# A change to a kernel

A Trainium2 kernel in raw Bass. Each change is traced through the code before it is run; then its result is given, and at the end why.

## The inputs

From the reference program:

~~~python
D_MODEL = 1024
BATCH = 1
SEQ = 1024
DEPTH = 2
DEC_BATCH = 8
DEC_SEQ = 4
PAST_LEN = 2048
PAGE_SIZE = 128
N_A_LAYERS = DEPTH // 2
N_B_LAYERS = DEPTH - N_A_LAYERS
GLA_HEADS = 4
GLA_DK = D_MODEL // (2 * GLA_HEADS)
GLA_DV = D_MODEL // GLA_HEADS
GLA_QK = GLA_HEADS * GLA_DK
GLA_VD = GLA_HEADS * GLA_DV
GLA_GATE_RANK = 16
GLA_GATE_TAU = 16.0
GLA_CHUNK = 64
GLA_SPLITS = (GLA_QK, 2 * GLA_QK, 2 * GLA_QK + GLA_VD, 2 * GLA_QK + 2 * GLA_VD)
GLA_IN = 2 * GLA_QK + 2 * GLA_VD + GLA_GATE_RANK
ATT_HEAD_DIM = 64
ATT_HEADS = D_MODEL // ATT_HEAD_DIM
ATT_KV_HEADS = max(1, ATT_HEADS // 8)
ATT_GROUP = ATT_HEADS // ATT_KV_HEADS
D_ATT = ATT_HEADS * ATT_HEAD_DIM
KV_W = ATT_KV_HEADS * ATT_HEAD_DIM
WINDOW = 128
WIN_BUF = min(WINDOW, PAST_LEN)
N_BUCKETS = 32
MAX_DISTANCE = 128
D_FF = 2816
CONV_W = 3
EPS = 1e-6
kernel_name = 'yoco_gla_swa_sink_convffn_step'
_drawn_inputs = setup_inputs
def setup_inputs(seed: int = 0) -> dict:
    key = jax.random.key(seed)
    keys = list(jax.random.split(key, 32))
    def nrm(shape, scale):
        return scale * jax.random.normal(keys.pop(), shape, jnp.float32)
    def gain(shape):
        return 1.0 + 0.05 * jax.random.normal(keys.pop(), shape, jnp.float32)
    out = {}
    out['x_prompt'] = nrm((BATCH, SEQ, D_MODEL), 1.0)
    out['x_sample'] = nrm((DEC_BATCH, DEC_SEQ, D_MODEL), 1.0)
    out['state_gla'] = nrm((N_A_LAYERS, DEC_BATCH, GLA_HEADS, GLA_DK, GLA_DV), 0.5)
    out['cache_conv'] = nrm((DEPTH, DEC_BATCH, CONV_W - 1, D_FF), 1.0)
    out['cache_k_win'] = nrm((DEC_BATCH, WIN_BUF, ATT_KV_HEADS, ATT_HEAD_DIM), 1.0)
    out['cache_v_win'] = nrm((DEC_BATCH, WIN_BUF, ATT_KV_HEADS, ATT_HEAD_DIM), 1.0)
    out['g_mix_pre'] = gain((DEPTH, D_MODEL))
    out['g_mix_post'] = gain((DEPTH, D_MODEL))
    out['g_ffn_pre'] = gain((DEPTH, D_MODEL))
    out['g_ffn_post'] = gain((DEPTH, D_MODEL))
    out['w_in_a'] = nrm((N_A_LAYERS, D_MODEL, GLA_IN), D_MODEL ** -0.5)
    out['w_gate_up'] = nrm((N_A_LAYERS, GLA_GATE_RANK, GLA_QK), GLA_GATE_RANK ** -0.5)
    out['b_gate'] = nrm((N_A_LAYERS, GLA_QK), 0.1)
    out['g_gla_out'] = gain((N_A_LAYERS, GLA_DV))
    out['w_out_a'] = nrm((N_A_LAYERS, GLA_VD, D_MODEL), GLA_VD ** -0.5)
    out['g_kv'] = gain((D_MODEL,))
    out['w_kv'] = nrm((D_MODEL, 2 * KV_W), D_MODEL ** -0.5)
    out['rel_bias'] = nrm((N_BUCKETS, ATT_HEADS), 0.5)
    out['w_q_b'] = nrm((N_B_LAYERS, D_MODEL, D_ATT), D_MODEL ** -0.5)
    out['sinks'] = nrm((N_B_LAYERS, ATT_HEADS), 0.5)
    out['w_o_b'] = nrm((N_B_LAYERS, D_ATT, D_MODEL), D_ATT ** -0.5)
    out['w_up'] = nrm((DEPTH, D_MODEL, 2 * D_FF), D_MODEL ** -0.5)
    out['conv_w'] = nrm((DEPTH, CONV_W, D_FF), CONV_W ** -0.5)
    out['conv_b'] = nrm((DEPTH, D_FF), 0.02)
    out['w_down'] = nrm((DEPTH, D_FF, D_MODEL), D_FF ** -0.5)
    return out
def setup_inputs(seed=0):
    import zlib
    import numpy as np
    out = dict(_drawn_inputs(seed))
    spreads = {}
    factors = {'sinks': 8.0, 'conv_b': 3.24}
    for name, (base, spread) in spreads.items():
        noise = np.random.default_rng([zlib.crc32(name.encode()), seed]).standard_normal(out[name].shape)
        drawn = base * np.exp(spread * noise) if base else spread * noise
        out[name] = __import__('jax').numpy.asarray(drawn.astype(out[name].dtype))
    for name, factor in factors.items():
        out[name] = (out[name] * factor).astype(out[name].dtype)
    return out
~~~

## The kernel

This version passes the check below. Parts that the changes do not touch are left out, as marked.

~~~python
import math
from contextlib import ExitStack
import numpy as np
import concourse.bass as bass
from concourse import mybir
fp32 = mybir.dt.float32
fp32r = mybir.dt.float32r
bf16 = mybir.dt.bfloat16
ALU = mybir.AluOpType
ACT = mybir.ActivationFunctionType
AX = mybir.AxisListType
P = 128
D = 1024
KT = D // P
# ... lines 15 to 23 left out
LEVELS = (64, 32, 16, 8)
# ... lines 25 to 52 left out
HB = HP // WIN
# ... lines 54 to 57 left out
KH = KT // 2
KV_TILE = 13
def weight_order():
# ... lines 61 to 64 left out
    def gla_row(what, h, t=0):
        b = W_M0 + 2 + HW * h
        if what in "qk":
            return (W_M0, W_M0 + 1)["qk".index(what)] if h == 0 else b - HW + (4, 6)["qk".index(what)]
        return {"v": b + t, "r": b + 2 + t, "o": b + (7 if h < H - 1 else 4) + t}[what]
    def ffn_tile(f, t):
# ... lines 71 to 73 left out
        if (f, t) == (1, KV_TILE):
# ... lines 75 to 111 left out
        X, p = divmod(q, 8)
        put(("aq", X, p), W_M1 + HW * (p // 4) + p % 4)
    def att_downs(k):
        X, d = divmod(k, 4)
# ... lines 116 to 137 left out
def build(nc, wall, xT, gains, ffnpar, wgate, state, kcT, vc, ck, cv, onehot, masks, smask, bmask,
          scanm, ident_in, bmask4, smask4, table, sinks,
          yT, gla_p, gla_s, conv_new, kwin_p, kwin_s, vwin_p, vwin_s):
    h_dram = [nc.dram_tensor(f"h_scratch{X}", [P, KT, HALF[X][1]], fp32, kind="Internal").ap() for X in range(2)]
    r_dram = nc.dram_tensor("bias_scratch", [NQ * P * RL], fp32, kind="Internal").ap()
# ... lines 143 to 146 left out
    with ctx:
        base = nc.sbuf_base
        at = [((base if isinstance(base, int) else base()) + 31) // 32 * 32]
        def place(name, shape, dt=fp32, offset=None):
            size = math.prod(shape[1:]) * (2 if dt == bf16 else 4)
            size = (size + 31) // 32 * 32
            off = at[0] if offset is None else offset
            if offset is None:
# ... lines 155 to 158 left out
        WX = [HALF[X][1] for X in range(2)]
        WM = WX[1]
        U_ = WM * 4
        AH = [place(f"act_hi{X}", [P, KT, WX[X]], fp32r) for X in range(2)]
        AL = [place(f"act_lo{X}", [P, KT, WX[X]], fp32r) for X in range(2)]
        ACC = [place(f"acc{X}", [P, KT, WX[X]]) for X in range(2)]
        NM_AT = at[0]
        NM = [place("normed0", [P, KH, WX[0]], offset=NM_AT), place("normed1", [P, KH, WX[1]])]
# ... lines 167 to 219 left out
        SS = place("scores", [P, 2, 2, NBW])
# ... lines 221 to 264 left out
        e_sq, e_f, e_ss, e_ms, e_rs, e_n, e_h, st_lo = (
            sem("edge_" + x) for x in ("squares", "folded", "summed", "logs", "rstd", "norm", "hi", "lo"))
# ... lines 267 to 270 left out
        nm_done, ah_done, al_done = sem("pre_norm_done"), sem("act_hi_done"), sem("act_lo_done")
# ... lines 272 to 279 left out
        lv_d, lv_e, lv_qk, lv_pe, lv_m, lv_a = (sem(f"level_{x}") for x in ("diff", "exp", "qk", "scores", "masked", "added"))
# ... lines 281 to 287 left out
        fp_in, u0_set, pre = sem("ffn_par_in"), sem("u_zeroed"), sem("prefix_copied")
# ... lines 289 to 297 left out
        sn, sk, sf, sa, es, rc, sc = (sem("att_" + x) for x in ("sinks_negated", "sink", "scores", "biased", "exp", "rden", "scaled"))
        tf, te, of, xh, xl = (sem("att_" + x) for x in ("pt", "pt_copied", "o", "hi", "lo"))
        xsn, xsf, xsa, xsb, xmx, xex, xrc, xsc, xtf, xte, xof, xoh, xol = (
            sem("samp_" + x) for x in ("scores_new", "scores", "biased", "masked", "max", "exp", "rden", "scaled", "pt", "pt_copied", "o", "hi", "lo"))
# ... lines 302 to 311 left out
        PASSES = [(0, 1)] + [(i, X) for i in range(1, 4) for X in range(2)] + [(4, 0)]
        NORMS = tally([(i, kind, X) for i, X in PASSES for kind in (("pre",), ("post", "pre"), ("post", "kv"), ("post", "pre"), ("post",))[i]])
        ACTS = tally([(i, kind, X) for i, X in PASSES for kind in (("pre",), ("pre",), ("kv", "mix"), ("pre",), ())[i]])
        POSTS = tally([(i, X) for i, X in PASSES if i])
        POST_G = {1: G_MIX_POST, 2: G_FFN_POST, 3: G_MIX_POST + 8, 4: G_FFN_POST + 8}
        PRE_G = {(0, "pre"): G_MIX_PRE, (1, "pre"): G_FFN_PRE, (2, "kv"): G_KV, (2, "mix"): G_MIX_PRE + 8,
                 (3, "pre"): G_FFN_PRE + 8}
# ... lines 319 to 347 left out
        def w_rest(dve, b):
            if b < NW:
                dve.wait_ge(w_hi, b + 1)
                nc.vector.tensor_tensor(WL[:, b % RING], WR[:, b % RAW], WH[:, b % RING].bitcast(fp32),
                                        ALU.subtract).then_inc(w_lo, 1)
# ... lines 353 to 356 left out
        def project(pe, X, b, c, bank, full, ks=range(KT)):
            o, n = CHUNKS[X][c]
            s = b % RING
            for k in ks:
                wh, wl = WH[:, s, k * P:(k + 1) * P], WL[:, s, k * P:(k + 1) * P]
                for w, a, first in ((wl, AH, True), (wh, AL, False), (wh, AH, False)):
                    last = nc.tensor.matmul(PS[:, bank, 0:n], w, a[X][:, k, o:o + n],
                                            start=(k == 0 and first), stop=(k == KT - 1 and w is wh and a is AH))
            if ks[-1] == KT - 1:
                last.then_inc(full, 1)
        FIRST, SECOND, ALL = range(0, KH), range(KH, KT), range(KT)
        def down_units(X, group=None):
# ... lines 369 to 392 left out
        def part(m):
            return slice(m * KH, (m + 1) * KH)
        def act_square(act, i, kind, X, m):
            n = NORMS[i, kind, X]
            if m:
                act.wait_ge(ps_done, 2 * n - 1)
            if kind == "post":
                act.wait_ge(dn_add, DN[LAST[i, X]] + (m + 1) * KH * len(CHUNKS[X]))
                prior = {(1, 0): (0, "pre", 1), (1, 1): (1, "pre", 0), (2, 0): (1, "pre", 1), (2, 1): (2, "mix", 0),
                         (3, 0): (2, "mix", 1), (3, 1): (3, "pre", 0), (4, 0): (3, "pre", 1)}[i, X]
                if m == 0:
                    act.wait_ge(al_done, 2 * ACTS[prior])
# ... lines 405 to 409 left out
            nc.scalar.activation(NM[X][:], ACC[X][:, part(m)], ACT.Square).then_inc(sq_done, 1)
        def dve_fold(dve, i, kind, X, m):
            n = NORMS[i, kind, X]
            x = NM[X]
# ... lines 414 to 423 left out
        def pe_sum(pe, i, kind, X, bank):
            n = NORMS[i, kind, X]
# ... lines 426 to 429 left out
        def act_rstd(act, i, kind, X, bank):
            n = NORMS[i, kind, X]
# ... lines 432 to 435 left out
        def pair(y):
            return slice(2 * y, 2 * y + 2)
        def act_h_load(act, i, X, y):
# ... lines 439 to 445 left out
            for c, a, b, o in SEGS[X]:
                src = xT[c, :, pair(y), a:b] if i == 1 else h_dram[X][:, pair(y), o:o + b - a]
                act.dma_start(NM[X][:, pair(y % 2), o:o + b - a], src).then_inc(h_in[y % 2], 16)
# ... lines 449 to 456 left out
        def dve_residual(dve, i, X, y):
# ... lines 458 to 460 left out
            a = ACC[X][:, pair(y)]
            nc.vector.tensor_tensor(a, a, NM[X][:, pair(y % 2)], ALU.add).then_inc(ha_done, 1)
        def dve_norm(dve, i, kind, X, m, z):
            a = ACTS[i, kind, X]
            dve.wait_ge(rs_done, NORMS[i, "kv" if kind == "mix" else kind, X])
            if m:
                dve.wait_ge(al_done, 2 * a - 1)
            elif kind == "mix":
                dve.wait_ge(al_done, 2 * a - 2)
            for n in (2 * z, 2 * z + 1):
                last = nc.vector.scalar_tensor_tensor(NM[X][:, n], ACC[X][:, m * KH + n], col(PRE_G[i, kind] + m * KH + n),
                                                      RS[X][:], ALU.mult, ALU.mult)
            if z:
                last.then_inc(nm_done, 1)
        def act_hi(act, i, kind, X, m):
            a = ACTS[i, kind, X]
            if kind == "mix":
# ... lines 478 to 489 stand in the diff
            if name[:2] == "sq":
                act_square(act, i, "post", X, int(name[2]))
            elif name == "root":
                act_rstd(act, i, "post", X, bank)
            elif name[0] == "h" and name[1] != "i":
                act_h_load(act, i, X, int(name[1]))
            elif name[:2] == "Sq":
                act_square(act, i, next_kind(i), X, int(name[2]))
                if name == "Sq0" and i:
                    act_h_store(act, i, X)
            elif name == "Root":
                act_rstd(act, i, next_kind(i), X, bank)
            elif name[:2] == "hi":
                act_hi(act, i, next_kind(i), X, int(name[2]))
        def dve_step(dve, i, X, name):
            k = int(name[1])
            if name[0] == "f":
                dve_fold(dve, i, "post", X, k)
            elif name[0] == "s":
                dve_scale(dve, i, X, k)
            elif name[0] == "a":
                dve_residual(dve, i, X, k)
            elif name[0] == "F":
# ... lines 513 to 518 stand in the diff
            elif name == "Sum":
                pe_sum(pe, i, next_kind(i), X, bank)
        TURNS = 2 * H
        LV = (4, 0, 1, 2, 3)
# ... lines 523 to 532 stand in the diff
            X, h = divmod(u, H)
            return [(X, 1 - X, name) for name in table[X].get((place_, h), ())]
        def levels_of(buf, L):
            v = buf[:, 0:HP].rearrange("p (n s) -> p n s", s=2 * L)
            return v[:, :, 0:L], v[:, :, L:2 * L], v[:, :, L - 1:L]
        def pe_gla(pe):
            pe.wait_ge(w_lo, BLK["glr", 0] + 1)
            pe.wait_ge(rb_row, 1)
            for y in range(4):
                pe.wait_ge(st_lo, y + 1)
                project(pe, 0, BLK["glr", 0], 0, 0, glr_full, range(2 * y, 2 * y + 2))
# ... lines 544 to 549 left out
            def query(u, ks):
                X = u // H
                pe.wait_ge(w_lo, BLK["q", u] + 1)
                for c in range(len(CHUNKS[X])):
                    project(pe, X, BLK["q", u], c, 4 + c, qk_full, ks)
            def key(u, ks):
                X = u // H
                pe.wait_ge(w_lo, BLK["k", u] + 1)
                for c in range(len(CHUNKS[X])):
                    if X and ks is not SECOND:
                        pe.wait_ge(qk_ev, QK["q", u, c])
                    project(pe, X, BLK["k", u], c, (5, 4 + c)[X], qk_full, ks)
            def value(u, t, ks):
                X = u // H
                pe.wait_ge(w_lo, BLK["v", u, t] + 1)
                for c in range(len(CHUNKS[X])):
                    project(pe, X, BLK["v", u, t], c, 2 * t + c, v_full_, ks)
# ... lines 567 to 572 left out
            def turn(u):
                X, h = divmod(u, H)
                more = u + 1 < TURNS
                def outgate(t, ks):
                    pe.wait_ge(w_lo, BLK["r", u, t] + 1)
                    for c in range(len(CHUNKS[X])):
                        if t and X:
                            pe.wait_ge(r_ev, VR[u, 0, c])
                        project(pe, X, BLK["r", u, t], c, 4 + (c if X else t), r_full, ks)
# ... lines 582 to 661 left out
                outgate(0, FIRST)
# ... lines 663 to 666 left out
                outgate(1, FIRST)
# ... lines 668 to 670 left out
                if more:
                    pe.wait_ge(r_ev, VR[u, (u + 1) // H, last_c])
                    if u == H - 1:
                        pe.wait_ge(al_done, 2 * ACTS[0, "pre", 1])
# ... lines 675 to 678 left out
                    query(u + 1, FIRST)
# ... lines 680 to 685 left out
                if more:
                    gates(u + 1)
                    pe.wait_ge(r_ev, VR[u, 1, last_c])
                    key(u + 1, FIRST)
# ... lines 690 to 699 left out
                if more:
# ... lines 701 to 703 left out
                    value(u + 1, 0, FIRST)
                else:
                    pe.wait_ge(os_ev, h + 1)
                    pe_first_block(pe, 0, "u", FIRST)
# ... lines 708 to 738 left out
        def dve_gla(dve):
# ... lines 740 to 745 left out
            def log_sigmoid(u):
# ... lines 747 to 749 left out
                nc.vector.scalar_tensor_tensor(z, z, 0.0, t1, ALU.min, ALU.subtract).then_inc(gt, 1)
# ... lines 751 to 758 left out
            def distance(u, s):
                X, n = u // H, LV[s]
                if s == 0:
# ... lines 762 to 764 left out
                    last = nc.vector.tensor_tensor(o, f, f[:, :, FINE // 2 - 1:FINE // 2].broadcast_to(list(f.shape)), ALU.subtract)
                    if X:
                        f = B8[:, HP:WM].rearrange("p (n s) -> p n s", s=LS)
                        o = T1[:, HP:WM].rearrange("p (n s) -> p n s", s=LS)
                        last = nc.vector.tensor_tensor(o, f, f[:, :, 1:2].broadcast_to(list(f.shape)), ALU.subtract)
# ... lines 770 to 773 left out
                tl, tr, _ = levels_of(T1, LEVELS[n])
                shape = list(left.shape)
                nc.vector.tensor_tensor(tl, ref.broadcast_to(shape), left, ALU.subtract)
                nc.vector.tensor_tensor(tr, right, ref.broadcast_to(shape), ALU.subtract).then_inc(lv_d, 1)
            def decayed(u, s):
# ... lines 779 to 785 left out
                L = LEVELS[n]
                tl, tr, _ = levels_of(T1, L)
                nc.vector.tensor_tensor(levels_of(QT[s % 2], L)[1], levels_of(Q, L)[1], tr, ALU.mult)
                nc.vector.tensor_tensor(levels_of(KTl[s % 2], L)[0], levels_of(K, L)[0], tl, ALU.mult).then_inc(lv_qk, 1)
            def masked(u, s):
# ... lines 791 to 801 left out
                L = LEVELS[n]
                nb = CH // (2 * L)
                mask = MLEV[:, n].rearrange("p (n s) -> p n s", s=2 * L)[:, :, L:2 * L].unsqueeze(1).broadcast_to([P, HB, nb, L])
                scores = PS[:, 6 + s % 2].rearrange("p (c n s) -> p c n s", c=HB, s=2 * L)[:, :, :, L:2 * L]
                nc.vector.tensor_tensor(TM[:, s % 2].rearrange("p (c n s) -> p c n s", c=HB, s=L), scores, mask,
                                        ALU.mult).then_inc(lv_m, 1)
            def added(u, s):
                L = LEVELS[LV[s]]
# ... lines 810 to 821 left out
            dve.wait_ge(qk_ev, QK["k", 0, 0])
            rest_after(dve, ("k", 0))
            decayed(0, 0)
            distance(0, 1)
            for t in range(2):
                rest_after(dve, ("v", 0, t))
            def turn(u):
                X, h = divmod(u, H)
                more = u + 1 < TURNS
                W = WX[X]
                if u:
# ... lines 833 to 838 stand in the diff
                distance(u, 2)
                masked(u, 0)
                decayed(u, 2)
                distance(u, 3)
                masked(u, 1)
                decayed(u, 3)
                added(u, 1)
                rest_after(dve, ("r", u, 0))
                distance(u, 4)
                masked(u, 2)
                decayed(u, 4)
# ... lines 850 to 853 left out
                last = nc.vector.tensor_tensor(o, f[:, :, CH - 1:CH].broadcast_to(list(f.shape)), f, ALU.subtract)
                if X:
                    f = Z[:, HP:WM].rearrange("p (n s) -> p n s", s=LS)
                    o = T1[:, HP:WM].rearrange("p (n s) -> p n s", s=LS)
                    last = nc.vector.tensor_tensor(o, f[:, :, LS - 1:LS].broadcast_to(list(f.shape)), f, ALU.subtract)
# ... lines 859 to 869 left out
                for step in gla_steps(DVE_GLA, u, "scores"):
                    dve_step(dve, *step)
# ... lines 872 to 889 left out
                    else:
                        nc.vector.scalar_tensor_tensor(after, before, EL[:, c:c + 1], delta, ALU.mult, ALU.add).then_inc(s_upd, 1)
                if more:
                    rest_after(dve, ("q", u + 1))
                for step in gla_steps(DVE_GLA, u, "states"):
                    dve_step(dve, *step)
                if more:
                    log_sigmoid(u + 1)
                    running_sums(u + 1)
                if X:
                    for b in range(NB):
                        dve.wait_ge(ss_full, 8 * h + b + 1)
                        nc.vector.scalar_tensor_tensor(SB[:, b], SB[:, b], EL[:, 8 + b:9 + b], PS[:, 6 + b % 2, 0:DV],
# ... lines 903 to 908 stand in the diff
                for d in range(2):
                    nc.vector.scalar_tensor_tensor(O[:, d, 0:W], O[:, d, 0:W], col(G_GLA + d), RS0[:, 0:W],
                                                   ALU.mult, ALU.mult).then_inc(gq_o, 1)
                dve.wait_ge(gq_o, 3 * u + 2)
                dve.wait_ge(gq_si, u + 1)
                nc.vector.tensor_tensor(O[:, :, 0:W], O[:, :, 0:W], R[:, :, 0:W], ALU.mult).then_inc(gq_o, 1)
                if more:
                    distance(u + 1, 0)
                    rest_after(dve, ("v", u + 1, 0))
                else:
                    rest_after(dve, ("u", 0, 0))
                dve.wait_ge(gq_h, u + 1)
                nc.vector.tensor_tensor(OL0[:, :, 0:W], O[:, :, 0:W], OH0[:, :, 0:W].bitcast(fp32), ALU.subtract).then_inc(gq_l, 1)
                units = len(down_units(X))
                for m in range(units):
# ... lines 924 to 930 left out
                    if m == 3 * units // 4:
                        for step in gla_steps(DVE_GLA, u, "sums"):
                            dve_step(dve, *step)
# ... lines 934 to 938 left out
        def act_gla(act):
# ... lines 940 to 1001 left out
            def turn(u):
# ... lines 1003 to 1014 left out
                for step in gla_steps(ACT_GLA, u, "start"):
                    act_step(act, *step, 0)
# ... lines 1017 to 1048 left out
                for step in gla_steps(ACT_GLA, u, "middle"):
                    act_step(act, *step, 0)
# ... lines 1051 to 1061 left out
                for step in gla_steps(ACT_GLA, u, "outputs"):
                    act_step(act, *step, 0)
# ... lines 1064 to 1091 left out
                for step in gla_steps(ACT_GLA, u, "end"):
                    act_step(act, *step, 0)
# ... lines 1094 to 1103 left out
        def x_load(sp, m):
            for c, a, b, o in SEGS[1]:
                sp.dma_start(ACC[1][:, part(m), o:o + b - a], xT[c, :, part(m), a:b]).then_inc(x_in[m], 16)
        def sp_bias_rows(sp, first, end):
            sp.dma_start(r_dram.rearrange("(h p m) -> h p m", p=P, m=RL)[first:end],
                         RB[first:end].unsqueeze(1).broadcast_to([end - first, P, RL])).then_inc(rb_out, 16)
        def sp_gla(sp):
            sp.dma_start(WG[:], wgate[0]).then_inc(wg_in, 16)
            for b in range(RAW, BLK["u", 0, 0]):
                if names[b][0] == "r" and names[b][2] == 0 and names[b][1] + 1 < TURNS:
                    u = names[b][1] + 1
                    sp.wait_ge(g_full, AT_TURN[u - 1, len(CHUNKS[(u - 1) // H]) - 1])
                    sp.dma_start(WG[:], wgate[u % H]).then_inc(wg_in, 16)
                w_load(sp, b)
                if names[b] in (("v", 0, 0), ("r", 0, 0)):
                    x_load(sp, ("v", "r").index(names[b][0]))
# ... lines 1120 to 1128 stand in the diff
                    if f < 3 or name[0] in "fsah" and name[:2] != "hi" or name == "root"]
        def ffn_group(f, t):
            if t % 2 or (t == 0 and f % 2 == 0):
                return None
            return (f, t // 2 - 1) if t else (f - 1, FG - 1)
        def ffn_tiles(l):
            return [(f, t) for f in (2 * l, 2 * l + 1) for t in range(FT)]
        def pe_ffn_tile(pe, f, t):
            X, n = f % 2, len(CHUNKS[f % 2])
            if t == 0:
                pe.wait_ge(al_done, 2 * ACTS[FFN_I[f], "pre", X])
# ... lines 1140 to 1146 left out
            if ffn_steps(PE_NAMES, f, t):
                pe.wait_ge(dn_add, dn_end((f, t // 2 - 1)))
                for step in ffn_steps(PE_NAMES, f, t):
                    pe_step(pe, *step, 6)
            if f == 1 and t == KV_TILE:
                pe.wait_ge(al_done, 2 * ACTS[2, "kv", 0])
# ... lines 1153 to 1156 left out
            if f == 1 and t == KV_TILE + 2:
# ... lines 1158 to 1177 left out
        def pe_ffn(pe, l):
            for f, t in ffn_tiles(l):
# ... lines 1180 to 1182 left out
                if group is None:
                    continue
                if t in (4, 10) and (t == 4 or f < 3):
                    i, X = FFN_PASS[f]
                    pe.wait_ge(ms_done, NORMS[i, "post" if t == 4 else next_kind(i), X])
                if f == 1 and t == KV_TILE + 1:
                    pe.wait_ge(kv_ev, KVF[0, 1, 0])
                if f == 1 and t == KV_TILE + 3:
                    pe.wait_ge(kt_ev, 1)
                pe_ffn_downs(pe, *group)
        def dve_ffn_lo(dve, f, t):
            W = WX[f % 2]
            dve.wait_ge(hh, FT * f + t + 1)
            nc.vector.tensor_tensor(HL[:, t % 2, 0:W], HF[:, t % 2, 0:W], HH[:, t % 2, 0:W].bitcast(fp32),
                                    ALU.subtract).then_inc(hl, 1)
        def dve_ffn_adds(dve, f, g):
            X = f % 2
            if g == 0:
                dve.wait_ge(h_out[X], 16 * FFN_I[f])
            for m in range(len(down_units(X))):
                down_add(dve, X, (f, g), m, 4 + m % 4, g == 0)
        def dve_ffn(dve, l):
# ... lines 1205 to 1210 left out
            def conv(f, t):
# ... lines 1212 to 1214 left out
                if X:
# ... lines 1216 to 1219 left out
                    nc.vector.tensor_copy(tail(U)[:, :, 0:2],
                                          PAR[:, t, 0:16].rearrange("p (b s) -> p b s", s=2)).then_inc(pre, 1)
# ... lines 1222 to 1240 left out
                    dve.wait_ge(hl, T_ - 1)
                for c, (o, w_) in enumerate(CHUNKS[X]):
                    dve.wait_ge(val_full, TILE[f, t, c])
                    bank = 2 + (t % 2 if n == 1 else c)
                    end = min(o + w_, HP)
                    last = nc.vector.tensor_tensor(H_[:, o:end], C[:, o:end], PS[:, bank, 0:end - o], ALU.mult)
                    if o + w_ > HP:
                        last = nc.vector.tensor_tensor(H_[:, HP:WX[X]].rearrange("p (b s) -> p b s", s=LS), tail(C)[:, :, 0:LS],
                                                       PS[:, bank, end - o:w_].rearrange("p (b s) -> p b s", s=LS), ALU.mult)
                    last.then_inc(h_made, 1)
# ... lines 1251 to 1256 stand in the diff
                if f % 2 or t:
                    rest_after(dve, ("u", f, t))
                conv(f, t)
                if f == 1 and t == KV_TILE:
                    for x in range(2):
# ... lines 1262 to 1267 stand in the diff
                group = ffn_group(f, t)
                if group is not None:
                    dve_ffn_adds(dve, *group)
                    for x in range(2):
                        rest_after(dve, ("d", *group, x))
                dve_ffn_lo(dve, f, t)
        def act_ffn_downs_done(act, f, g):
            act.wait_ge(dn_full, dn_end((f, g)))
            for t in range(2):
                round_after(act, ("d", f, g, t))
        def act_ffn(act, l):
# ... lines 1279 to 1281 left out
            def bias(f, t):
# ... lines 1283 to 1299 left out
                if X:
                    act.wait_ge(pre, FT * l + t + 1)
# ... lines 1302 to 1307 left out
            for f, t in ffn_tiles(l):
# ... lines 1309 to 1311 left out
                for step in ffn_steps(ACT_FFN[0], f, t):
                    act_step(act, *step, 6)
                if f == 1 and t == KV_TILE:
# ... lines 1315 to 1318 left out
                if f == 1 and t in (KV_TILE + 1, KV_TILE + 2):
                    act_hi(act, 2, "mix", 0, t - KV_TILE - 1)
# ... lines 1321 to 1325 left out
                if f == 1 and t == KV_TILE + 2:
                    act.wait_ge(kt_full, 1)
                    nc.scalar.activation(VTOK[:, 0:HB].rearrange("p a n -> p (a n)"), PS[:, 6], ACT.Copy).then_inc(kt_ev, 1)
                C = CB[:, t % 2]
                act.wait_ge(cv2, FT * f + t + 1)
                nc.scalar.activation(C[:, 0:cv], C[:, 0:cv], ACT.Gelu_apprx_tanh).then_inc(gl, 1)
                for step in ffn_steps(ACT_FFN[1], f, t):
                    act_step(act, *step, 6)
                group = ffn_group(f, t)
                if group is not None:
                    act_ffn_downs_done(act, *group)
# ... lines 1337 to 1343 stand in the diff
            act.wait_ge(u_full if what == "u" else val_full, TILE[f, 0, 0])
            round_after(act, (what, f, 0))
        def act_y_store(act):
            for m in range(2):
                act.wait_ge(ha_done, 4 * POSTS[4, 0] - 2 + 2 * m)
                for c, a, b, o in SEGS[0]:
                    act.dma_start(yT[c, :, part(m), a:b], ACC[0][:, part(m), o:o + b - a]).then_inc(y_out, 16)
        NIT, PAIRS, WINDOWS = 16 * HB, 16, 8
        def it_of(g):
            q, i = divmod(g, HB)
            X = q // 8
            return X, q, i, HB * X + i, (WIN if g % (8 * HB) % HB == 0 and X == 0 else 0)
# ... lines 1356 to 1368 stand in the diff
            return (2, 1) if s < NIT // 2 else (3, 0)
        def pe_att(pe):
            def query(q, ks):
                X, p = divmod(q, 8)
                if q == 0:
                    pe.wait_ge(al_done, 2 * ACTS[2, "mix", 0])
                    pe.wait_ge(u_ev, TILE[1, FT - 1, 0])
                pe.wait_ge(w_lo, BLK["aq", X, p] + 1)
                for c in range(len(CHUNKS[X])):
                    if ks is not SECOND and q:
                        k = (q - 1) // 2
# ... lines 1380 to 1387 left out
                        if q >= 11 and q % 2 and c == 0:
                            pe.wait_ge(xsa, 3 * (k - 5) + 3)
                            if q >= 13:
                                pe.wait_ge(ms_done, NORMS[3, "post" if q == 13 else "pre", 0])
                    project(pe, X, BLK["aq", X, p], c, 5 + c if q else 0, q_full, ks)
            def scores(g):
# ... lines 1394 to 1429 left out
            def downs(k, units):
                _, X, d = group(k)
# ... lines 1432 to 1447 left out
            def keys_values(x, m):
                pe.wait_ge(al_done, 2 * ACTS[2, "kv", 1] - 1 + m)
                pe.wait_ge(w_lo, BLK["kv", 1, x] + 1)
                pe.wait_ge(dn_add, dn_end(group(0)))
                for c in range(2):
                    if x:
                        pe.wait_ge(kv_ev, KVF[1, 0, c])
                    project(pe, 1, BLK["kv", 1, x], c, 6 + c, kv_full, (FIRST, SECOND)[m])
# ... lines 1456 to 1510 left out
            for s in range(NIT + 4):
                k, w = divmod(s, 8)
                d = k - 4
                if s < NIT:
                    scores(s)
                if s == 0:
                    pe.wait_ge(dn_add, dn_end((1, FG - 1)))
                if w < 2 and k < 8:
                    query(2 * k + 1, (FIRST, SECOND)[w])
                elif w < 4 and k < 7:
                    if k == 3 and w == 2:
                        pe.wait_ge(al_done, 2 * ACTS[2, "mix", 1])
                    query(2 * k + 2, (FIRST, SECOND)[w - 2])
# ... lines 1524 to 1551 left out
                if s >= NIT:
                    pe_first_block(pe, 2, "u" if w < 2 else "val", (FIRST, SECOND)[w % 2])
            downs(7, range(len(down_units(1))))
        def dve_att(dve):
# ... lines 1556 to 1582 left out
            def lo(g):
# ... lines 1584 to 1586 left out
                nc.vector.tensor_tensor(OL1[:, q % 3, x], PS[:, 4, 0:2 * WIN], OH1[:, q % 3, x].bitcast(fp32),
                                        ALU.subtract).then_inc(xl, 1)
# ... lines 1589 to 1612 left out
            def s_max(d):
# ... lines 1614 to 1618 left out
                nc.vector.tensor_tensor(SST[:, 2:3], SKS[:, d:d + 1], SST[:, 0:1], ALU.subtract)
# ... lines 1620 to 1627 left out
            def s_lo(d):
                dve.wait_ge(xoh, d + 1)
                for t in range(2):
                    slot = (2 * (d + 4) + t) % 3
                    last = nc.vector.tensor_tensor(OL1[:, slot, HP:WM], PS[:, 7, SAMP * t:SAMP * t + SAMP],
                                                   OH1[:, slot, HP:WM].bitcast(fp32), ALU.subtract)
                last.then_inc(xol, 1)
            for s in range(NIT + 4):
# ... lines 1636 to 1659 left out
                        s_scaled(d - 1)
                    elif w == 3 and d:
                        s_lo(d - 1)
                    elif w == 5:
                        s_new(d)
                        s_add(d, 0)
                    elif w == 6:
                        s_add(d, 1)
                        s_masked(d)
                    elif w == 7:
                        s_max(d)
# ... lines 1671 to 1679 stand in the diff
            for t in range(2):
                rest_after(dve, ("ao", 1, 3, t))
        def act_att(act):
            act.wait_ge(q_full, AQ[0, 0, 0])
            round_after(act, ("aq", 0, 0))
            act_ffn_downs_done(act, 1, FG - 1)
            act.wait_ge(cn_out, 16)
            def query(q):
                X, p = divmod(q, 8)
                if q >= 2:
                    act.wait_ge(sf, HB * (q - 1))
# ... lines 1691 to 1774 left out
            for s in range(NIT + 4):
# ... lines 1776 to 1791 left out
                if k == 2 and w in (1, 3):
                    keys_values(w // 2)
                if s in (20, 22):
                    by_token((s - 20) // 2)
                if d >= 0:
                    if w == 7:
                        s_exps(d)
                    elif w < 3 and d:
                        s_turned(d - 1, w)
                    elif w == 3 and d:
                        s_hi(d - 1)
# ... lines 1803 to 1810 stand in the diff
        def sp_bias(sp, q):
            if q >= 2:
                sp.wait_ge(sa, HB * (q - 1))
            for e in range(2):
                sp.dma_start(BI[:, q % 2, e], bass.AP(r_dram.tensor, (2 * (q % 8) + e) * (P * RL) + (WIN - 1),
                                                      [[RL - 1, P], [1, 2 * WIN]])).then_inc(bi_in[q % 2], 16)
        def sp_sample_bias(sp, d):
            if d >= 2:
                sp.wait_ge(xsa, 3 * (d - 2) + 3)
            for t in range(2):
                for e in range(2):
# ... lines 1822 to 1847 left out
        def sp_rest(sp):
            for b in range(BLK["u", 0, 0], NW):
# ... lines 1850 to 1861 left out
                elif name == ("u", 1, KV_TILE + 3):
# ... lines 1863 to 1884 left out
                    sp.wait_ge(kw_out, 16 * 20)
                    sp_key_cache(sp, 0)
                    sp_value_cache(sp, 0)
                    sp_sample_bias(sp, 0)
                    sp_sample_bias(sp, 1)
                elif name == ("aq", 1, 5):
                    sp_sample_bias(sp, 2)
                elif name == ("ao", 1, 1, 1):
                    sp_key_cache(sp, 1)
                    sp_sample_bias(sp, 3)
                elif name == ("ao", 1, 2, 1):
# ... lines 1896 to 1905 stand in the diff
            sp.dma_start(OHR[:], onehot).then_inc(tb_in, 16)
            for dst, src in ((ident, ident_in), (GC, gains), (SINK, sinks[0])):
                sp.dma_start(dst[:], src).then_inc(c_in, 16)
            sp.wait_ge(tb_one, 1)
            sp.dma_start(TBL[0:32], table).then_inc(tb_in, 16)
            for y in range(4):
                for c, a, b, o in SEGS[0]:
                    sp.dma_start(ACC[0][:, pair(y), o:o + b - a], xT[c, :, pair(y), a:b]).then_inc(st_in[y], 16)
            for b in range(RAW):
                w_load(sp, b)
            for dst, src in ((MLEV, masks), (SMASK, smask), (BMASK, bmask), (SCM, scanm[:, :, HP:HP + WM])):
                sp.dma_start(dst[:], src).then_inc(m0c_in, 16)
            sp_gla(sp)
            sp_rest(sp)
            sp.wait_ge(cn, FT * 4)
            sp.dma_start(conv_new[1], CN[:]).then_inc(cn_out, 16)
            sp.wait_ge(y_out, 16 * (4 + 4 + 4))
            sp.wait_ge(cn_out, 32)
            sp.wait_ge(gp_out, 16 * H)
            sp.wait_ge(st_out, 16 * H)
            sp.wait_ge(kw_out, 16 * 20)
# ... lines 1927 to 1935 stand in the diff
            act.wait_ge(one, 1)
            nc.scalar.activation(EPSC[:, 1:2], EPSC[:, 0:1], ACT.Square)
            for y in range(4):
                act.wait_ge(st_in[y], 32)
                if y >= 2:
                    act.wait_ge(e_f, y - 1)
                nc.scalar.activation(NM[0][:, pair(y % 2)], ACC[0][:, pair(y)], ACT.Square).then_inc(e_sq, 1)
            for b in range(2):
                w_round(act, b)
            nc.scalar.activation(EPSC[:, 1:2], EPSC[:, 0:1], ACT.Ln)
            act.wait_ge(e_ss, 4)
# ... lines 1947 to 1949 left out
            for y in range(4):
                act.wait_ge(e_n, y + 1)
                nc.scalar.activation(AH[0][:, pair(y)], NM[0][:, pair(y % 2)], ACT.Copy).then_inc(e_h, 1)
            w_round(act, 2)
        def dve_first_norm(dve):
            for y in range(4):
                dve.wait_ge(e_sq, y + 1)
                x = NM[0][:, pair(y % 2)]
# ... lines 1958 to 1963 left out
            def norm(y):
                if y >= 2:
                    dve.wait_ge(st_lo, y - 1)
                for n in (2 * y, 2 * y + 1):
                    last = nc.vector.scalar_tensor_tensor(NM[0][:, n % 4], ACC[0][:, n], col(G_MIX_PRE + n), RS[0][:],
                                                          ALU.mult, ALU.mult)
                last.then_inc(e_n, 1)
            def lo(y):
                dve.wait_ge(e_h, y + 1)
                nc.vector.tensor_tensor(AL[0][:, pair(y)], NM[0][:, pair(y % 2)], AH[0][:, pair(y)].bitcast(fp32),
                                        ALU.subtract).then_inc(st_lo, 1)
# ... lines 1975 to 1988 left out
        HLAST = AL[1][:].bitcast(fp32)
        def pe_last(pe):
            def sums(c):
# ... lines 1992 to 1998 left out
            for m in range(2 * KT):
                if m == KT + KH:
                    sums(0)
                down_unit(pe, 1, LAST_DOWNS, m, [BLK["d", 3, FG - 1, t] for t in range(2)],
                          [HH[:, t] for t in range(2)], [HL[:, t] for t in range(2)], 4 + m % 4, 4)
            sums(1)
        def dve_last(dve):
# ... lines 2006 to 2009 left out
            def result(c, y):
# ... lines 2011 to 2016 left out
                a = ACC[1][:, pair(y), o:o + n]
                nc.vector.tensor_tensor(a, a, HLAST[:, pair(y), o:o + n], ALU.add).then_inc(e_h, 1)
# ... lines 2019 to 2035 left out
        def act_last(act):
# ... lines 2037 to 2039 left out
            def square(c, y):
# ... lines 2041 to 2044 left out
                nc.scalar.activation(squares_row(y), ACC[1][:, pair(y), o:o + n], ACT.Square).then_inc(e_sq, 1)
            def root(c):
# ... lines 2047 to 2061 left out
            root(0)
            for y in range(2, 4):
                square(1, y)
            root(1)
# ... lines 2066 to 2071 left out
        @block.vector
        def _(dve):
            nc.vector.memset(EPSC[:, 0:1], EPS)
            nc.vector.memset(ones[:], 1.0).then_inc(one, 1)
            nc.vector.memset(TBL[:], 1.0).then_inc(tb_one, 1)
            dve.wait_ge(rb_full, 1)
            nc.vector.tensor_copy(RB[:], PS[0:NQ, 0, 0:RL]).then_inc(rb_row, 1)
            dve.wait_ge(c_in, 48)
            nc.vector.tensor_scalar(SINK[:], SINK[:], -1.0, None, ALU.mult).then_inc(sn, 1)
            dve_first_norm(dve)
            dve_gla(dve)
            dve_ffn(dve, 0)
            dve_att(dve)
            dve_ffn(dve, 1)
            dve_last(dve)
        @block.scalar
        def _(act):
            act_first_norm(act)
            act_gla(act)
            act_ffn(act, 0)
            act_att(act)
            act_ffn(act, 1)
            act_last(act)
        @block.tensor
        def _(pe):
            pe.wait_ge(tb_in, 32)
            nc.tensor.matmul(PS[0:NQ, 0, 0:RL], TBL[:], OHR[:], start=True, stop=True).then_inc(rb_full, 1)
            pe.wait_ge(c_in, 48)
            pe.wait_ge(one, 1)
            pe_first_norm(pe)
            pe_gla(pe)
            pe_ffn(pe, 0)
            pe_att(pe)
            pe_ffn(pe, 1)
            pe_last(pe)
# ... lines 2107 to 2192 left out
def kernel(**inputs):
# ... lines 2194 to 2197 left out
    aps = {n: nc.dram_tensor(n, a.shape, mybir.dt.from_np(a.dtype), kind="ExternalInput").ap() for n, a in arrays.items()}
    for n, shape in _OUTS.items():
        aps[n] = nc.dram_tensor(n, shape, fp32, kind="ExternalOutput").ap()
# ... lines 2201 to 2211 left out
~~~

## The check

Each version is built for the chip and then run in the instruction-level simulator with its race detector on. The run must end, and the outputs must be finite and agree with the reference within bounds. A version can fail by a data race, a semaphore race, a deadlock, NaN or inf, wrong values, a read of memory that it has not written, or a refusal by the build. The simulator fills memory that was never written with NaN and refuses most reads of bytes that still belong to an earlier tile.

## Change 1, to the kernel above

~~~diff
--- before.py
+++ after.py
@@ -478,12 +478,12 @@
                 act.wait_ge(kv_full, KVF[X, 1, len(CHUNKS[X]) - 1])
             act.wait_ge(nm_done, 2 * a - 1 + m)
             nc.scalar.activation(AH[X][:, part(m)], NM[X][:], ACT.Copy).then_inc(ah_done, 1)
-        def lo_rest(engine, queue, i, kind, X, m):
-            queue.wait_ge(ah_done, 2 * ACTS[i, kind, X] - 1 + m)
-            engine.tensor_tensor(AL[X][:, part(m)], NM[X][:], AH[X][:, part(m)].bitcast(fp32),
-                                 ALU.subtract).then_inc(al_done, 1)
-        def pool_lo(pool, i, kind, X, m):
-            lo_rest(nc.gpsimd, pool, i, kind, X, m)
+        def dve_lo(dve, i, kind, X, m, z):
+            dve.wait_ge(ah_done, 2 * ACTS[i, kind, X] - 1 + m)
+            last = nc.vector.tensor_tensor(AL[X][:, pair(2 * m + z)], NM[X][:, pair(z)], AH[X][:, pair(2 * m + z)].bitcast(fp32),
+                                           ALU.subtract)
+            if z:
+                last.then_inc(al_done, 1)
         def next_kind(i):
             return "kv" if i == 2 else "pre"
         def act_step(act, i, X, name, bank):
@@ -513,6 +513,8 @@
                 dve_fold(dve, i, next_kind(i), X, k)
             elif name[0] == "n":
                 dve_norm(dve, i, next_kind(i), X, k, "ab".index(name[2]))
+            elif name[0] == "l":
+                dve_lo(dve, i, next_kind(i), X, k, "ab".index(name[2]))
         def pe_step(pe, i, X, name, bank):
             if name == "sum":
                 pe_sum(pe, i, "post", X, bank)
@@ -523,10 +525,11 @@
         ACT_GLA = ({("middle", 0): ("Sq0",), ("end", 0): ("Sq1",), ("start", 1): ("Root",), ("end", 1): ("hi0",), ("end", 2): ("hi1",)},
                    {("middle", 0): ("sq0",), ("end", 0): ("sq1",), ("start", 1): ("root", "h0", "h1"), ("end", 1): ("h2", "h3"),
                     ("middle", 2): ("Sq0",), ("end", 2): ("Sq1",), ("start", 3): ("Root",), ("middle", 3): ("hi0",), ("outputs", 3): ("hi1",)})
-        DVE_GLA = ({("states", 0): ("F0",), ("sums", 0): ("F1",), ("states", 1): ("n0a", "n0b"), ("states", 2): ("n1a", "n1b")},
+        DVE_GLA = ({("states", 0): ("F0",), ("sums", 0): ("F1",), ("states", 1): ("n0a", "n0b"), ("sums", 1): ("l0a",),
+                    ("scores", 2): ("l0b",), ("states", 2): ("n1a", "n1b"), ("sums", 2): ("l1a",), ("start", 3): ("l1b",)},
                    {("states", 0): ("f0",), ("sums", 0): ("f1",), ("states", 1): ("s0", "s1", "a0", "a1"),
                     ("sums", 1): ("s2", "s3", "a2", "a3"), ("states", 2): ("F0",), ("sums", 2): ("F1",),
-                    ("scores", 3): ("n0a", "n0b"), ("states", 3): ("n1a", "n1b")})
+                    ("scores", 3): ("n0a", "n0b"), ("states", 3): ("l0a", "l0b", "n1a", "n1b"), ("squares", 3): ("l1a", "l1b")})
         PE_GLA = ({0: "Sum"}, {0: "sum", 2: "Sum"})
         SUMS_AT = {1: (0, "pre", 1), H + 1: (1, "post", 0), H + 3: (1, "pre", 0)}
         def gla_steps(table, u, place_):
@@ -833,6 +836,8 @@
                     dve.wait_ge(dn_full, dn_end(("gla", u - 1)))
                     for t in range(2):
                         rest_after(dve, ("o", u - 1, t))
+                for step in gla_steps(DVE_GLA, u, "start"):
+                    dve_step(dve, *step)
                 nc.vector.memset(levels_of(QT[1], LEVELS[0])[0], 0.0)
                 nc.vector.memset(levels_of(KTl[1], LEVELS[0])[1], 0.0)
                 decayed(u, 1)
@@ -903,6 +908,8 @@
                                                        ALU.mult, ALU.add).then_inc(ss_upd, 1)
                 dve.wait_ge(gq_sq, u + 1)
                 nc.vector.tensor_tensor(SQ0[:, 0, 0:W], SQ0[:, 0, 0:W], SQ0[:, 1, 0:W], ALU.add).then_inc(gq_f, 1)
+                for step in gla_steps(DVE_GLA, u, "squares"):
+                    dve_step(dve, *step)
                 if more:
                     rest_after(dve, ("k", u + 1))
                 dve.wait_ge(gq_rs, u + 1)
@@ -1120,9 +1127,9 @@
         FFN_I, FFN_PASS = (1, 1, 3, 3), ((1, 1), (2, 0), (3, 1), (4, 0))
         PE_FFN = {3: "sum", 9: "Sum"}
         DVE_FFN = ({1: ("f0",), 2: ("f1",), 4: ("s0", "s1"), 5: ("a1", "s2", "s3"), 6: ("a3",), 7: ("F0",), 8: ("F1",),
-                    10: ("n0a", "n0b"), 11: ("n1a", "n1b")},
-                   {4: ("a0",), 5: ("a2",)})
-        ACT_FFN = ({1: ("sq1",), 3: ("root",), 5: ("h3",), 6: ("Sq0",), 7: ("Sq1",), 9: ("Root",), 10: ("hi0",), 11: ("hi1",)},
+                    10: ("n0a", "n0b"), 11: ("l0b", "n1a"), 13: ("l1b",)},
+                   {4: ("a0",), 5: ("a2",), 10: ("l0a",), 11: ("n1b",), 12: ("l1a",)})
+        ACT_FFN = ({1: ("sq1",), 3: ("root",), 5: ("h3",), 6: ("Sq0",), 7: ("Sq1",), 9: ("Root",), 10: ("hi0",), 12: ("hi1",)},
                    {0: ("sq0",), 2: ("h0", "h1"), 4: ("h2",)})
         def ffn_steps(table, f, t):
             return [(*FFN_PASS[f], name) for name in table.get(t, ())
@@ -1251,6 +1258,8 @@
             for f, t in ffn_tiles(l):
                 for step in ffn_steps(DVE_FFN[0], f, t):
                     dve_step(dve, *step)
+                if f == 1 and t in (KV_TILE + 2, KV_TILE + 3):
+                    dve_lo(dve, 2, "mix", 0, t - KV_TILE - 2, 1)
                 if f == 1 and t in (KV_TILE + 1, KV_TILE + 2):
                     for z in range(2):
                         dve_norm(dve, 2, "mix", 0, t - KV_TILE - 1, z)
@@ -1262,6 +1271,8 @@
                         rest_after(dve, ("kv", 0, x))
                 for step in ffn_steps(DVE_FFN[1], f, t):
                     dve_step(dve, *step)
+                if f == 1 and t in (KV_TILE + 1, KV_TILE + 2):
+                    dve_lo(dve, 2, "mix", 0, t - KV_TILE - 1, 0)
                 if f % 2 or t:
                     rest_after(dve, ("val", f, t))
                 product(f, t)
@@ -1337,7 +1348,7 @@
                 act.wait_ge(h_made, TILE[f, t, n - 1])
                 nc.scalar.activation(HH[:, t % 2, 0:WX[X]], HF[:, t % 2, 0:WX[X]], ACT.Copy).then_inc(hh, 1)
         def pe_first_block(pe, f, what, ks):
-            pe.wait_ge(al_done, 2 * ACTS[FFN_I[f], "pre", 0])
+            pe.wait_ge(al_done, 2 * ACTS[FFN_I[f], "pre", 0] - (ks is FIRST))
             pe.wait_ge(w_lo, BLK[what, f, 0] + 1)
             project(pe, 0, BLK[what, f, 0], 0, 0 if what == "u" else 2, u_full if what == "u" else val_full, ks)
         def act_first_block(act, f, what):
@@ -1356,13 +1367,14 @@
         def group(k):
             return ("att", k // 4, k % 4)
         ACT_AT = {0: ("sq0",), 1: ("sq1",), 2: ("h0", "h1"), 3: ("root",), 5: ("h2",), 6: ("h3",), 8: ("Sq0",), 9: ("Sq1",),
-                  11: ("Root",), 13: ("hi0",), 15: ("hi1",),
+                  11: ("Root",), 12: ("hi0",), 14: ("hi1",),
                   38: ("sq0",), 39: ("sq1",), 41: ("h0", "h1"), 47: ("root",), 50: ("h2",), 51: ("h3",), 52: ("Sq0",), 53: ("Sq1",),
                   55: ("Root",), 57: ("hi0",), 60: ("hi1",)}
         DVE_AT = {1: ("f0",), 2: ("f1",), 4: ("s0", "s1"), 5: ("a0", "s2"), 6: ("a1", "s3"), 7: ("a2",), 8: ("a3",), 9: ("F0",),
-                  10: ("F1",), 12: ("n0a",), 13: ("n0b",), 15: ("n1a", "n1b"),
+                  10: ("F1",), 12: ("n0a", "n0b"), 13: ("l0a", "l0b"), 14: ("n1a", "n1b"), 15: ("l1a", "l1b"),
                   39: ("f0",), 40: ("f1",), 48: ("s0",), 49: ("s1",), 50: ("a0", "s2"), 51: ("a1", "s3"), 52: ("a2", "a3"),
-                  53: ("F0",), 54: ("F1",), 56: ("n0a",), 57: ("n0b",), 59: ("n1a",), 60: ("n1b",)}
+                  53: ("F0",), 54: ("F1",), 56: ("n0a",), 57: ("n0b",), 58: ("l0a", "l0b"), 59: ("n1a",), 60: ("n1b",),
+                  61: ("l1a",), 62: ("l1b",)}
         PE_AT = {3: "sum", 11: "Sum", 47: "sum", 55: "Sum"}
         SUM_BANK = {3: 6, 11: 6, 47: 5, 55: 5}
         def pass_at(s):
@@ -1671,9 +1683,12 @@
                 if s in DVE_AT:
                     for name in DVE_AT[s]:
                         dve_step(dve, *pass_at(s), name)
-                if s in (18, 21):
+                if s in (18, 22):
                     for z in range(2):
-                        dve_norm(dve, 2, "mix", 1, (s - 18) // 3, z)
+                        dve_norm(dve, 2, "mix", 1, (s - 18) // 4, z)
+                if s in (21, 24):
+                    for z in range(2):
+                        dve_lo(dve, 2, "mix", 1, (s - 21) // 3, z)
             rest_after(dve, ("u", 2, 0))
             rest_after(dve, ("val", 2, 0))
             adds(7, range(len(down_units(1))))
@@ -1803,8 +1818,8 @@
                 if s in ACT_AT:
                     for name in ACT_AT[s]:
                         act_step(act, *pass_at(s), name, SUM_BANK.get(s))
-                if s in (20, 22):
-                    act_hi(act, 2, "mix", 1, (s - 20) // 2)
+                if s in (20, 23):
+                    act_hi(act, 2, "mix", 1, (s - 20) // 3)
             for what in ("u", "val"):
                 act_first_block(act, 2, what)
             downs_done(7)
@@ -1896,10 +1911,6 @@
                     sp_value_cache(sp, 1)
         BIAS_AFTER = {("aq", 0, 6): 4, ("aq", 1, 0): 6, ("aq", 1, 1): 7, ("ao", 0, 3, 0): 8, ("aq", 1, 3): 9, ("ao", 1, 0, 0): 10,
                       ("aq", 1, 5): 11, ("ao", 1, 1, 0): 12, ("aq", 1, 7): 13, ("ao", 1, 2, 1): 14, ("val", 2, 0): 15}
-        def pool_activations(pool):
-            for i, kind, X in ACTS:
-                for m in range(2):
-                    pool_lo(pool, i, kind, X, m)
         block = ctx.enter_context(nc.Block())
         @block.sync
         def _(sp):
@@ -1927,9 +1938,6 @@
             for X in range(2):
                 sp.wait_ge(h_out[X], 16 * 3)
             sp.wait_ge(rb_out, 16 * 8)
-        @block.gpsimd
-        def _(pool):
-            pool_activations(pool)
         def squares_row(y):
             return NM[1][:, y].rearrange("p (r n) -> p r n", r=2)
         def act_first_norm(act):
~~~

### Trace

1. The diff, in its order.
 - `lo_rest`/`pool_lo` become `dve_lo`, in two halves `z`: it reads `NM[X]` and `AH[X]`, writes `AL[X]`, waits on `ah_done`, and increments `al_done` at z=1.
 - `dve_step` learns "l" names.
 - `DVE_GLA` gains "l" entries and the places "start" and "squares", and two loops run them.
 - `DVE_FFN` and `ACT_FFN`: "l" entries; `n1b` goes to the second list at 11; `hi1` moves from 11 to 12.
 - `dve_ffn`: the mix lows at tiles 14, 15 and 16.
 - `pe_first_block`: one less on `al_done` for FIRST.
 - `ACT_AT`/`DVE_AT`: `hi0` at 12, `hi1` at 14, "l" names added.
 - Attention mix: norms at 18 and 22, lows at 21 and 24, highs at 20 and 23.
 - The Pool block and `pool_activations` go.

2. Coverage. Pool walked all of `ACTS`: (0,pre,1), (1,pre,0), (1,pre,1), (2,kv,0), (2,mix,0), (2,kv,1), (2,mix,1), (3,pre,0), (3,pre,1), two increments each, 18 in all. The DVE places are: GLA turns 1-3, GLA turn 7, f=0 tiles 10-13, f=1 tiles 10-13, f=1 tiles 14-16, s=13/15, s=21/24, s=58-62, and f=2 tiles 10-13. That is nine passes in the same order. For f=3 the filter admits only initials in "fsah" (or "root"), so no "l" runs. The count stays 18.

3. Operands. `NM[X][:, pair(z)]` is [P,2,W], `AH` and `AL` at `pair(2*m+z)` likewise. For m=1, z=1 this is k=6,7 against NM 2,3, which matches `part(1)` = 4..7. The engine form is that of `lo(y)` in `dve_first_norm`: fp32 minus bitcast fp32r into fp32r, all in SBUF. `pair` is defined above. Legal.

4. Could half z=0 be unfinished when `al_done` rises? Both are VectorE instructions. The Trainium skill's PSUM page states that the VectorE queue is strict FIFO, and its VectorE page states that the next op does not start until the pipe empties, warning only that a same-engine read of fresh data needs a semaphore. No DVE instruction reads `AL` right behind the write; the reader is PE, behind the second half's increment. A held z=0 result is therefore older than the increment.

5. NM reuse. `NM[0]` and `NM[1]` share the offset `NM_AT`. Does `n1a` overwrite rows that `l0a` still reads? `dve_norm` with m=1 has `dve.wait_ge(al_done, 2 * a - 1)`, incremented by `l0b`. Queue order on DVE: GLA scores 2 `l0b`, states 2 `n1a`; turn 7 states "l0a","l0b","n1a","n1b"; FFN tile 11 "l0b","n1a"; s=13 then 14; s=58 then 59. None waits on a later instruction of its own queue. The next post square waits `al_done, 2 * ACTS[prior]`, and mix m=0 waits `2 * a - 2`. All closed.

6. GLA, first half. Turn 1: `n0b` at states, ACT `hi0` at end, DVE `l0a` at sums. Can DVE at sums wait on ACT at end of the same turn? The old table already has "Sq1" at ("end",0) and its fold "F1" at ("sums",0), the same edge, so ACT reaches end without DVE work beyond sums. Turn 2: `l0b` at scores; `n1b` at states; `hi1` at end; `l1a` at sums; turn 3 `l1b` at start. PE first demands `al_done, 2 * ACTS[0, "pre", 1]` at u=3 after its out gates, and DVE's start in turn 3 asks only for `ah_done` already raised.

7. GLA turn 7. DVE scores `n0a n0b`; ACT middle `hi0`; DVE states `l0a`. The old middle/states edge (`Sq0`, `F0`) shows that states may wait for middle. Then `n1b`, ACT outputs `hi1`, DVE squares `l1a`. Before waiting there DVE has issued the `gq_f` increment and the sample state updates. Only a wait by ACT on `gq_o` before outputs would close a cycle; ACT lines 1051 to 1061 are left out.

8. PE in turn 7. `pe_first_block(..., FIRST)` used to want both halves. If it still did, it would need `l1b`, which stands behind `ss_full` and `gq_sq`. It now waits for 2A-1, raised by `l0b` at states, ahead of those waits. `project` with FIRST reads k 0..3 only, exactly `part(0)` of `AH` and `AL`. SECOND waits for the full count and reads 4..7. Its place relative to PE's sample-state and gated-norm sums lies in lines 708 to 738, left out. `ks is FIRST` holds by identity for the tuple `(FIRST, SECOND)[w % 2]` as well.

9. FFN f=1. Tile 10: `n0b`, ACT `hi0` in its first list, DVE `l0a` after conv. Tile 11: `l0b`, `n1a`, conv, `n1b`. Tile 12: ACT `hi1` before gelu, DVE `l1a` after conv. DVE waits only after conv has supplied the gelu's input, and `hi1` stands before that gelu. Tile 13: `l1b` is the first DVE work, and PE's `2 * ACTS[2, "kv", 0]` at tile 13 is met. f=0 and f=2 follow the same tiles, with PE needing the result only at the next f's t=0.

10. Mix for X=0. Tile 14: norm m=0 waits 2a-2, raised by `l1b` at 13; then conv; ACT `act_hi` waits `kv_full`, whose kv low weights DVE made at tile 12; then DVE low (0,0). Tile 15: low (0,1) precedes norm 1 in the text, so 2a-1 is met. After conv, low (1,0) waits for ACT's tile 15 high, which precedes `kt_full`. Tile 16: low (1,1). Could `AL[0]` be overwritten while the kv projection reads it? Its `ah_done` wait follows ACT's `kv_full` wait. Closed. Query 0 wants 2*ACTS[2,mix,0], after tile 21.

11. Attention. HB=4, NIT=64. s=12: DVE `n0b`, ACT `hi0`; 13: lows; 14: `n1`, `hi1`; 15: lows. ACT waiting on DVE in the same s occurred before at 13 and 15. `keys_values` on PE waits 2A-1+m and ACT evacuates at s=17 and 19. DVE waits in s=13 and 15 are for ACT's preceding step, so no same-step cycle.
 Mix: norm index (18-18)//4=0, (22-18)//4=1; high (20-20)//3=0, (23-20)//3=1; low (21-21)//3=0, (24-21)//3=1. PE wants the full mix at k=3, w=2, s=26, two steps after the last low.
 Pass (3,0): `hi0` 57, lows 58, `n1` 59-60, `hi1` 60, lows 61-62; PE's first block starts at s=64.

12. Removed block. The printed Pool work consisted only of the lows, and its waits (`ah_done`) travel with `dve_lo`. `al_done` now has one producer, DVE, so no mixed increments arise. No new memory is allocated.

13. Weighing. No fault is found in the printed lines. The riskiest access is turn 7: `n1a` overwriting `NM[0]` after `l0a` and `l0b`, closed by `dve.wait_ge(al_done, 2 * a - 1)`. The residual risk is a wait cycle in turn 7 through "squares" or the SECOND block, where PE and ACT lines are left out. The forecast is a pass.

Verdict before the run: it passes the check (chance of passing: 85 in 100).

### Result

The version passed the check. It also gave the right result on a Trainium2 chip.

## Why change 1 passed

A near version deadlocked:

~~~text
DeadlockException: Deadlock detected!
simulate(): machine quiescent with 17 timeline(s) still parked — deadlock:
  core 0 I-13832: parked on SemWait { wait: SyncWait { sync_type: semaphore, id: 139, ant_name: Some("act_lo_done"), wait_mode: sem_ge_imm, wait_value: Some(4), wait_reg: None }, receive_overhead_ns: 12 }
  core 0 I-2267: parked on SemWait { wait: SyncWait { sync_type: semaphore, id: 183, ant_name: Some("sstate_full"), wait_mode: sem_ge_imm, wait_value: Some(29), wait_reg: None }, receive_overhead_ns: 7 }
[cut]
~~~

From that version to this one:

~~~diff
--- before.py
+++ after.py
@@ -530,5 +530,5 @@
                    {("states", 0): ("f0",), ("sums", 0): ("f1",), ("states", 1): ("s0", "s1", "a0", "a1"),
                     ("sums", 1): ("s2", "s3", "a2", "a3"), ("states", 2): ("F0",), ("sums", 2): ("F1",),
-                    ("scores", 3): ("n0a", "n0b"), ("states", 3): ("l0a", "l0b", "n1a", "n1b"), ("samples", 3): ("l1a", "l1b")})
+                    ("scores", 3): ("n0a", "n0b"), ("states", 3): ("l0a", "l0b", "n1a", "n1b"), ("squares", 3): ("l1a", "l1b")})
         PE_GLA = ({0: "Sum"}, {0: "sum", 2: "Sum"})
         SUMS_AT = {1: (0, "pre", 1), H + 1: (1, "post", 0), H + 3: (1, "pre", 0)}
@@ -907,8 +907,8 @@
                         nc.vector.scalar_tensor_tensor(SB[:, b], SB[:, b], EL[:, 8 + b:9 + b], PS[:, 6 + b % 2, 0:DV],
                                                        ALU.mult, ALU.add).then_inc(ss_upd, 1)
-                for step in gla_steps(DVE_GLA, u, "samples"):
-                    dve_step(dve, *step)
                 dve.wait_ge(gq_sq, u + 1)
                 nc.vector.tensor_tensor(SQ0[:, 0, 0:W], SQ0[:, 0, 0:W], SQ0[:, 1, 0:W], ALU.add).then_inc(gq_f, 1)
+                for step in gla_steps(DVE_GLA, u, "squares"):
+                    dve_step(dve, *step)
                 if more:
                     rest_after(dve, ("k", u + 1))
@@ -1349,5 +1349,5 @@
                 nc.scalar.activation(HH[:, t % 2, 0:WX[X]], HF[:, t % 2, 0:WX[X]], ACT.Copy).then_inc(hh, 1)
         def pe_first_block(pe, f, what, ks):
-            pe.wait_ge(al_done, 2 * ACTS[FFN_I[f], "pre", 0])
+            pe.wait_ge(al_done, 2 * ACTS[FFN_I[f], "pre", 0] - (ks is FIRST))
             pe.wait_ge(w_lo, BLK[what, f, 0] + 1)
             project(pe, 0, BLK[what, f, 0], 0, 0 if what == "u" else 2, u_full if what == "u" else val_full, ks)
~~~

The place most likely to break is turn 7 of the GLA phase. There DVE makes the two halves of `AL[0]` between its own waits on PE. The near version shows one cycle.

`ACTS[1, "pre", 0]` is 2, so `pe_first_block(pe, 0, "u", FIRST)` asked for `act_lo_done` 4. That is I-13832. I-2267 waits for `sstate_full` 29. With h = 3 and `dve.wait_ge(ss_full, 8 * h + b + 1)` this is b = 4, so likely DVE inside its sample-state loop. The message does not name the engines. The fourth `al_done` increment comes from `l1b`, which stands after that loop in both versions. PE's own order there is in left-out lines, but with both waits parked, PE stood before the matmuls the loop still needed.

The rule comes from the code: each engine runs its stream in order, so a wait must be met by work placed ahead of the peer's block. The passing version asks FIRST only for `2 * ACTS[...] - (ks is FIRST)`, which is 3. `l0b` raises it at "states", before the loop. FIRST reads only k 0 to 3, the half that `l0b` completes.

Moving `l1a` and `l1b` from "samples" to "squares" also puts them behind the `gq_f` increment. Whether that move is needed by itself was not run.

The trace in hindsight. The forecast was right. Step 8 decided it: it says that a full-count wait in FIRST would need `l1b` behind `ss_full`, which is the near version's cycle, and that 3 is raised by `l0b` at "states".

Step 7 is false in "Only a wait by ACT on `gq_o` before outputs would close a cycle". A PE wait for `al_done` 4 placed before the sample-state matmuls closes one too, as the near run did.

Step 4 gives the VectorE page too strongly: the page adds that a next op that is not held starts before the pipe is empty, so that part does not show that half z=0 has finished.

Steps 7 and 8 rested on left-out PE and ACT lines. The pass settles both open doubts: neither "squares" nor the SECOND block closes a cycle. Step 13 named the `NM[0]` overwrite as riskiest, though the order of the turn 7 waits was the tighter place.

To carry over. When work moves from an otherwise idle engine's queue into a busy one, take each consumer's wait value and find which increment meets it, then check that the producer does not first wait for something the consumer issues later. Where a consumer reads only half of the data, check that its wait asks only for that half.
